# A change to a kernel

A Trainium2 kernel in Tile. Each change is traced through the code before it is run; then its result is given, and at the end why.

## The reference

~~~python
import numpy as np
def setup_inputs():
    batch, c_in, h, w, c_out, k = 16, 64, 64, 64, 64, 3
    return {
        "x": np.random.randn(batch, c_in, h, w).astype(np.float32),
        "weight": np.random.randn(c_out, c_in, k, k).astype(np.float32) * 0.1,
        "residual": np.random.randn(batch, c_out, h, w).astype(np.float32),
    }
def reference(x: np.ndarray, weight: np.ndarray, residual: np.ndarray) -> np.ndarray:
    batch, c_in, h, w = x.shape
    c_out, _, k, _ = weight.shape
    pad = k // 2
    x_pad = np.pad(x, ((0, 0), (0, 0), (pad, pad), (pad, pad)), mode='constant')
    output = np.zeros((batch, c_out, h, w), dtype=np.float32)
    for b in range(batch):
        for co in range(c_out):
            for ci in range(c_in):
                for kh in range(k):
                    for kw in range(k):
                        output[b, co] += weight[co, ci, kh, kw] * x_pad[b, ci, kh:kh+h, kw:kw+w]
    return (output + residual).astype(np.float32)
import numpy as _np_drawn
_drawn = setup_inputs
def setup_inputs():
    _np_drawn.random.seed(180759298)
    return _drawn()
~~~

## The kernel

This version passes the check below.

~~~python
import copy
from contextlib import ExitStack
import concourse.bass as bass
import concourse.tile as tile
from concourse import bass_utils, mybir
from concourse._compat import with_exitstack
FP32 = mybir.dt.float32
BF16 = mybir.dt.bfloat16
ADD = mybir.AluOpType.add
PE = mybir.EngineType.PE
@with_exitstack
def kernel_body(
    ctx: ExitStack,
    tc: tile.TileContext,
    x: bass.AP,
    weight: bass.AP,
    residual: bass.AP,
    out: bass.AP,
):
    nc = tc.nc
    B, C, H, W = x.shape
    CO = weight.shape[0]
    K = weight.shape[2]
    assert C == 64 and CO == 64 and K == 3 and H == 64 and W == 64 and B == 16
    NPIX = H * W
    NPAIR = B // 2
    J = H // 2
    JC = 8
    NCHUNK = J // JC
    NXR = 3
    NXP = 4
    NEARLY = 5
    res_bc = residual.rearrange("b c h w -> (b c) (h w)")
    out_bc = out.rearrange("b c h w -> (b c) (h w)")
    x_bc = x.rearrange("b c h w -> (b c) (h w)")
    w_flat = weight.rearrange("co ci kh kw -> co (ci kh kw)")
    pool = ctx.enter_context(tc.tile_pool(name="pool", bufs=1))
    psum = ctx.enter_context(tc.tile_pool(name="psum", bufs=1, space=bass.MemoryType.PSUM))
    ident = pool.tile([64, 64], FP32)
    ro = [pool.tile([128, NPIX], FP32, name=f"ro{p}") for p in range(NPAIR)]
    xr = [nc.alloc_sbuf_tensor(f"xr{i}", [128, NPIX], FP32) for i in range(NXR)]
    xp = [pool.tile([128, J + 1, W], BF16, name=f"xp{i}") for i in range(NXP)]
    wraw = nc.alloc_sbuf_tensor("wraw", [64, 576], FP32)
    wl = pool.tile([128, 2, 3, 2, 64], BF16)
    ps = [psum.tile([128, NCHUNK, JC, W], FP32, name=f"ps{i}") for i in range(2)]
    sem = lambda name: tc.alloc_semaphore(name)
    s_w = sem("s_w")
    s_x = [sem(f"s_x{i}") for i in range(NXR)]
    s_r = [sem(f"s_r{p}") for p in range(NPAIR)]
    s_out = sem("s_out")
    s_id = sem("s_id")
    s_wt = sem("s_wt")
    s_half = sem("s_half")
    s_pack = sem("s_pack")
    s_bank = sem("s_bank")
    s_conv = sem("s_conv")
    s_add = sem("s_add")
    def load_x(p):
        return nc.sync.dma_start(out=xr[p % NXR][:, :], in_=x_bc[128 * p : 128 * p + 128, :]).then_inc(s_x[p % NXR], 16)
    def load_ro(p):
        nc.sync.dma_start(out=ro[p][:, :], in_=res_bc[128 * p : 128 * p + 128, :]).then_inc(s_r[p], 16)
    def store(p):
        return nc.sync.dma_start(out=out_bc[128 * p : 128 * p + 128, :], in_=ro[p][:, :])
    def matmul(out_, lhsT, rhs, start, stop, ldweights):
        e = nc.tensor
        if ldweights:
            return e.matmul(out=out_, lhsT=lhsT, rhs=rhs, start=start, stop=stop, skip_group_check=True)
        return e.add_instruction(
            mybir.InstMatmult(
                name=nc.get_next_instruction_name(),
                engine=PE,
                ins=[e.lower_ap(rhs), e.lower_ap(lhsT)],
                outs=[e.lower_ap(out_)],
                start_tensor_calc=start,
                stop_tensor_calc=stop,
                tile_size=(128, 128),
                tile_position=(0, 0),
                bass_skip_group_check=True,
                ldweights=False,
            )
        )
    def to_the_front(dma):
        def fixed(ap):
            t = ap.bass_ap.tensor.name
            return mybir.PhysicalAccessPattern(
                ap=ap.ap, offset=ap.bass_ap.offset, dtype=ap.dtype, memref=t, memsetref=t + "_set", bass_ap=ap.bass_ap
            )
        front = nc.main_func.blocks[0].instructions
        here = nc.cur_bb.bb.instructions
        ins = here.pop()
        assert ins.name == dma.ins.name
        at = next(
            i for i, e in enumerate(front) if e.engine == mybir.EngineType.SP and isinstance(e, mybir.InstDrain)
        )
        front.insert(at, copy.replace(ins, ins=[fixed(a) for a in ins.ins], outs=[fixed(a) for a in ins.outs]))
    with tc.tile_critical(no_gpsimd_drain=True):
        for p in range(NPAIR):
            if p >= NXR:
                nc.sync.wait_ge(s_half, 2 * (p - NXR) + 3)
            i = load_x(p)
            if p == 0:
                to_the_front(i)
            load_ro(p)
        for p in range(NEARLY):
            nc.sync.wait_ge(s_add, 2 * p + 3)
            store(p).then_inc(s_out, 16)
        nc.gpsimd.memset(ident[:, :], 0.0).then_inc(s_id, 1)
        nc.gpsimd.wait_ge(s_id, 1)
        nc.gpsimd.affine_select(
            out=ident[:, :],
            in_=ident[:, :],
            compare_op=mybir.AluOpType.not_equal,
            fill=1.0,
            base=0,
            pattern=[[-1, 64]],
            channel_multiplier=1,
        ).then_inc(s_id, 1)
        for t in xp:
            nc.gpsimd.memset(t[0:64, 0, :], 0.0).then_inc(s_id, 1)
            nc.gpsimd.memset(t[64:128, J, :], 0.0).then_inc(s_id, 1)
        nc.gpsimd.memset(wl[0:64, 0, :, 1, :], 0.0).then_inc(s_id, 1)
        nc.gpsimd.memset(wl[64:128, 1, :, 0, :], 0.0).then_inc(s_id, 1)
        nc.scalar.dma_start(out=wraw[:, :], in_=w_flat[:, :]).then_inc(s_w, 16)
        for n in range(B):
            p, im = divmod(n, 2)
            hp = slice(64 * im, 64 * im + 64)
            x4 = xr[p % NXR].rearrange("q (j two w) -> q j two w", two=2, w=W)
            t = xp[n % NXP]
            if im == 0:
                nc.scalar.wait_ge(s_x[p % NXR], 16 * (p // NXR + 1))
            i = nc.scalar.copy(out=t[64:128, 0:J, :], in_=x4[hp, :, 0, :])
            i.then_inc(s_half, 1)
            if n >= NXP:
                i._wait_ge(s_conv, n - NXP + 1)
            nc.scalar.copy(out=t[0:64, 1 : J + 1, :], in_=x4[hp, :, 1, :]).then_inc(s_pack, 1)
        nc.vector.wait_ge(s_wt, 1)
        tpf = ps[0].rearrange("p c j w -> p (c j) w")
        blocks = ((0, 0, 0, 0), (1, 0, 0, 1), (1, 0, 1, 0), (0, 1, 0, 2), (0, 1, 1, 1), (1, 1, 1, 2))
        for half, d, par, kh in blocks:
            hp = slice(64 * half, 64 * half + 64)
            i = nc.vector.tensor_copy(out=wl[hp, d, :, par, :], in_=tpf[0:64, 3 * kh : 3 * kh + 3, :])
        i.then_inc(s_bank, 2)
        for n in range(B):
            p, im = divmod(n, 2)
            hp = slice(64 * im, 64 * im + 64)
            o4 = ro[p].rearrange("q (j two w) -> q j two w", two=2, w=W)
            psj = ps[n % 2].rearrange("q c j w -> q (c j) w")
            if im == 0:
                nc.vector.wait_ge(s_r[p], 16)
            for par in range(2):
                i = nc.vector.tensor_tensor(
                    out=o4[hp, :, par, :], in0=psj[64 * par : 64 * par + 64, :, :], in1=o4[hp, :, par, :], op=ADD
                )
                if par == 0:
                    i._wait_ge(s_conv, n + 1)
                i.then_inc(s_add if par == 0 or n == B - 1 else s_bank, 1)
        nc.tensor.wait_ge(s_id, 4 + 2 * NXP)
        nc.tensor.wait_ge(s_w, 16)
        wraw3 = wraw.rearrange("p (ci t) -> p ci t", t=9)
        for t in range(9):
            i = nc.tensor.transpose(out=ps[0][0:64, t // 8, t % 8, :], in_=wraw3[:, :, t], identity=ident[:, :])
        i.then_inc(s_wt, 1)
        with nc.Fori(0, B // NXP, 1, engines=[PE]):
            for n in range(NXP):
                nc.tensor.wait_ge(s_bank, 1).then_inc(s_bank, -1)
                nc.tensor.wait_ge(s_pack, 1).then_inc(s_pack, -1)
                order = [(1, 0), (1, 1), (0, 0), (0, 1), (2, 0), (2, 1)]
                for i, (kw, d) in enumerate(order):
                    xlo, xhi = max(0, 1 - kw), min(W, W + 1 - kw)
                    for c in range(NCHUNK):
                        j0 = JC * c
                        m = matmul(
                            ps[n % 2][:, c, :, xlo:xhi],
                            wl[:, d, kw, :, :].rearrange("q r c -> q (r c)"),
                            xp[n][:, j0 + d : j0 + d + JC, xlo + kw - 1 : xhi + kw - 1],
                            i == 0,
                            i == len(order) - 1,
                            c == 0,
                        )
                m.then_inc(s_conv, 1)
    for p in range(NEARLY, NPAIR):
        store(p)
    with tc.tile_critical(sync_engine=mybir.EngineType.Pool, no_gpsimd_drain=True):
        nc.gpsimd.wait_ge(s_out, 16 * NEARLY)
_INS = ['x', 'weight', 'residual']
_OUTS = [((16, 64, 64, 64), 'float32')]
def kernel(**inputs):
    import numpy as _np
    import concourse.bacc as _bacc
    import concourse.tile as _tile
    from concourse import mybir as _mybir
    from concourse.bass_utils import run_bass_kernel_spmd as _run
    nc = _bacc.Bacc("TRN2", target_bir_lowering=False, num_devices=1)
    arrays, args = {}, []
    for name in _INS:
        a = _np.ascontiguousarray(inputs[name])
        if a.dtype.kind in "iu":
            a = a.astype(_np.int64)
        arrays[f"in_{name}_dram"] = a
        args.append(nc.dram_tensor(f"in_{name}_dram", a.shape, _mybir.dt.from_np(a.dtype), kind="ExternalInput").ap())
    for i, (shape, dtype) in enumerate(_OUTS):
        dt = _mybir.dt.from_np(_np.dtype(dtype))
        args.append(nc.dram_tensor(f"out_{i}_dram", shape, dt, kind="ExternalOutput").ap())
    with _tile.TileContext(nc) as tc:
        kernel_body(tc, *args)
    r = _run(nc, [arrays], core_ids=[0])
    got = tuple(r.results[0][f"out_{i}_dram"] for i in range(len(_OUTS)))
    return got[0]
~~~

## The check

Each version is built for the chip and then run in the instruction-level simulator with its race detector on. The run must end, and the outputs must be finite and agree with the reference within bounds. A version can fail by a data race, a semaphore race, a deadlock, NaN or inf, wrong values, a read of memory that it has not written, or a refusal by the build. The simulator fills memory that was never written with NaN and refuses most reads of bytes that still belong to an earlier tile. Tile gives a tile its slot at its first write; tiles of one tag take their slots in the order in which the code first writes them, while other ready work may be reordered; a deadlock over slots is found when the kernel is built. The race detector takes semaphore waits and drains, with what follows from them, as order. Queue order serves between TensorE's matmuls and transposes, except in the row-tile case below; on another engine it does not order a compute instruction's write after an earlier compute instruction's read, whatever the distance. It also counts as data races, when nothing orders them, two engines on one PSUM bank and 32-partition quadrant, reads included; two matmuls from different row tiles of one tiling mode into one bank and quadrant; and two Pool instructions in which different Q7 cores both read or both write the same 16 partitions, the cores being counted from each operand's start partition. A wait on an engine's compute instruction covers its earlier compute instructions. Most reads of SBUF or PSUM bytes last written under another tensor's name are refused, padding included.

## Change 1, to the kernel above

~~~diff
--- before.py
+++ after.py
@@ -33,14 +33,14 @@
     res_bc = residual.rearrange("b c h w -> (b c) (h w)")
     out_bc = out.rearrange("b c h w -> (b c) (h w)")
     x_bc = x.rearrange("b c h w -> (b c) (h w)")
-    w_flat = weight.rearrange("co ci kh kw -> co (ci kh kw)")
+    w_rows = weight.rearrange("co (h ci) kh kw -> (co h) (ci kh kw)", h=2)
     pool = ctx.enter_context(tc.tile_pool(name="pool", bufs=1))
     psum = ctx.enter_context(tc.tile_pool(name="psum", bufs=1, space=bass.MemoryType.PSUM))
-    ident = pool.tile([64, 64], FP32)
+    ident = pool.tile([128, 128], FP32)
     ro = [pool.tile([128, NPIX], FP32, name=f"ro{p}") for p in range(NPAIR)]
     xr = [nc.alloc_sbuf_tensor(f"xr{i}", [128, NPIX], FP32) for i in range(NXR)]
     xp = [pool.tile([128, J + 1, W], BF16, name=f"xp{i}") for i in range(NXP)]
-    wraw = nc.alloc_sbuf_tensor("wraw", [64, 576], FP32)
+    wraw = nc.alloc_sbuf_tensor("wraw", [128, 288], FP32)
     wl = pool.tile([128, 2, 3, 2, 64], BF16)
     ps = [psum.tile([128, NCHUNK, JC, W], FP32, name=f"ps{i}") for i in range(2)]
     sem = lambda name: tc.alloc_semaphore(name)
@@ -55,8 +55,10 @@
     s_bank = sem("s_bank")
     s_conv = sem("s_conv")
     s_add = sem("s_add")
-    def load_x(p):
-        return nc.sync.dma_start(out=xr[p % NXR][:, :], in_=x_bc[128 * p : 128 * p + 128, :]).then_inc(s_x[p % NXR], 16)
+    def load_x(p, engine=nc.sync, cols=slice(0, NPIX)):
+        return engine.dma_start(out=xr[p % NXR][:, cols], in_=x_bc[128 * p : 128 * p + 128, cols]).then_inc(
+            s_x[p % NXR], 16
+        )
     def load_ro(p):
         nc.sync.dma_start(out=ro[p][:, :], in_=res_bc[128 * p : 128 * p + 128, :]).then_inc(s_r[p], 16)
     def store(p):
@@ -90,16 +92,22 @@
         ins = here.pop()
         assert ins.name == dma.ins.name
         at = next(
-            i for i, e in enumerate(front) if e.engine == mybir.EngineType.SP and isinstance(e, mybir.InstDrain)
+            i for i, e in enumerate(front) if e.engine == ins.engine and isinstance(e, mybir.InstDrain)
         )
         front.insert(at, copy.replace(ins, ins=[fixed(a) for a in ins.ins], outs=[fixed(a) for a in ins.outs]))
+    blocks = ((0, 0, 0, 0), (1, 0, 0, 1), (1, 0, 1, 0), (0, 1, 0, 2), (0, 1, 1, 1), (1, 1, 1, 2))
+    tp = ps[0].rearrange("p c j w -> p (c j w)")[:, 0 : 9 * 128].rearrange("p (t co h) -> p t co h", co=64, h=2)
+    def weight_block(h, half, d, par, kh):
+        at = 64 * half + 32 * h
+        return dict(out=wl[at : at + 32, d, :, par, :], in_=tp[0:32, 3 * kh : 3 * kh + 3, :, h])
     with tc.tile_critical(no_gpsimd_drain=True):
         for p in range(NPAIR):
             if p >= NXR:
                 nc.sync.wait_ge(s_half, 2 * (p - NXR) + 3)
-            i = load_x(p)
             if p == 0:
-                to_the_front(i)
+                to_the_front(load_x(p, cols=slice(0, NPIX // 2)))
+            else:
+                load_x(p)
             load_ro(p)
         for p in range(NEARLY):
             nc.sync.wait_ge(s_add, 2 * p + 3)
@@ -112,34 +120,42 @@
             compare_op=mybir.AluOpType.not_equal,
             fill=1.0,
             base=0,
-            pattern=[[-1, 64]],
+            pattern=[[-1, 128]],
             channel_multiplier=1,
         ).then_inc(s_id, 1)
+        nc.gpsimd.wait_ge(s_id, 2)
         for t in xp:
             nc.gpsimd.memset(t[0:64, 0, :], 0.0).then_inc(s_id, 1)
             nc.gpsimd.memset(t[64:128, J, :], 0.0).then_inc(s_id, 1)
         nc.gpsimd.memset(wl[0:64, 0, :, 1, :], 0.0).then_inc(s_id, 1)
         nc.gpsimd.memset(wl[64:128, 1, :, 0, :], 0.0).then_inc(s_id, 1)
-        nc.scalar.dma_start(out=wraw[:, :], in_=w_flat[:, :]).then_inc(s_w, 16)
+        to_the_front(load_x(0, nc.scalar, slice(NPIX // 2, NPIX)))
+        nc.scalar.dma_start(out=wraw[:, :], in_=w_rows[:, :]).then_inc(s_w, 16)
         for n in range(B):
             p, im = divmod(n, 2)
             hp = slice(64 * im, 64 * im + 64)
             x4 = xr[p % NXR].rearrange("q (j two w) -> q j two w", two=2, w=W)
             t = xp[n % NXP]
             if im == 0:
-                nc.scalar.wait_ge(s_x[p % NXR], 16 * (p // NXR + 1))
+                nc.scalar.wait_ge(s_x[p % NXR], 16 * (p // NXR + 1 + (p % NXR == 0)))
             i = nc.scalar.copy(out=t[64:128, 0:J, :], in_=x4[hp, :, 0, :])
             i.then_inc(s_half, 1)
             if n >= NXP:
                 i._wait_ge(s_conv, n - NXP + 1)
             nc.scalar.copy(out=t[0:64, 1 : J + 1, :], in_=x4[hp, :, 1, :]).then_inc(s_pack, 1)
+            if n == 0:
+                nc.scalar.wait_ge(s_wt, 1)
+                for b in blocks[3:]:
+                    for h in range(2):
+                        i = nc.scalar.copy(**weight_block(h, *b))
+                i.then_inc(s_wt, 1)
         nc.vector.wait_ge(s_wt, 1)
-        tpf = ps[0].rearrange("p c j w -> p (c j) w")
-        blocks = ((0, 0, 0, 0), (1, 0, 0, 1), (1, 0, 1, 0), (0, 1, 0, 2), (0, 1, 1, 1), (1, 1, 1, 2))
-        for half, d, par, kh in blocks:
-            hp = slice(64 * half, 64 * half + 64)
-            i = nc.vector.tensor_copy(out=wl[hp, d, :, par, :], in_=tpf[0:64, 3 * kh : 3 * kh + 3, :])
-        i.then_inc(s_bank, 2)
+        for k, b in enumerate(blocks[:3]):
+            for h in range(2):
+                i = nc.vector.tensor_copy(**weight_block(h, *b))
+                if k == h == 0:
+                    i.then_inc(s_bank, 2)
+        i.then_inc(s_wt, 1)
         for n in range(B):
             p, im = divmod(n, 2)
             hp = slice(64 * im, 64 * im + 64)
@@ -157,9 +173,13 @@
         nc.tensor.wait_ge(s_id, 4 + 2 * NXP)
         nc.tensor.wait_ge(s_w, 16)
         wraw3 = wraw.rearrange("p (ci t) -> p ci t", t=9)
+        tpf = ps[0].rearrange("p c j w -> p (c j w)")
         for t in range(9):
-            i = nc.tensor.transpose(out=ps[0][0:64, t // 8, t % 8, :], in_=wraw3[:, :, t], identity=ident[:, :])
+            i = nc.tensor.transpose(
+                out=tpf[0:32, 128 * t : 128 * t + 128], in_=wraw3[:, :, t], identity=ident[:, :]
+            )
         i.then_inc(s_wt, 1)
+        nc.tensor.wait_ge(s_wt, 3)
         with nc.Fori(0, B // NXP, 1, engines=[PE]):
             for n in range(NXP):
                 nc.tensor.wait_ge(s_bank, 1).then_inc(s_bank, -1)
~~~

### Trace

1. Hunks in order.
- `w_rows`: weight viewed as [128, 288], row `2*co + h`. `ident` becomes [128,128], `wraw` [128,288].
- `load_x` takes an engine and a column slice; still +16 on `s_x[p % NXR]`.
- `to_the_front` looks for the drain of `ins.engine`. New `tp` (a view of `ps[0]`, first 1152 fp32, `t co h`) and `weight_block`. The sync load for p = 0 covers columns 0..2047 only.
- `pattern=[[-1, 128]]`; a new `nc.gpsimd.wait_ge(s_id, 2)`.
- ScalarE issues the load of `xr0` columns 2048..4095, moved to the front; the `s_x` wait value changes; after image 0 ScalarE waits `s_wt >= 1`, copies `blocks[3:]` out of `ps[0]` and adds 1 to `s_wt`.
- VectorE copies `blocks[:3]`; `s_bank` +2 moves to its first copy; +1 on `s_wt` at its last.
- Transposes write `tpf[0:32, 128*t : 128*t+128]`; TensorE then waits `s_wt >= 3`.

2. Weight values. Row `2*co + h` of `wraw` holds ci = 32h..32h+31 with 9 taps each, 288 elements. `wraw3[:, :, t]` is [128, 32]; its transpose is [32, 128] with column `2*co + h`, which matches `"p (t co h) -> p t co h"`. `weight_block` writes `wl[at : at + 32]` with `at = 64 * half + 32 * h`, so ci = 32h + ci' lands in partition 64·half + ci. Starts are 0, 32, 64, 96. Shapes are [32, 3, 64] on both sides. The six blocks and the two memsets cover all eight (half, d, par) cells of `wl`. Input is fp32 PSUM, output bf16 SBUF, legal for both engines. The layout is right.

3. Transpose banks. Tap t occupies fp32 columns 128t..128t+127, and a bank holds 512. Taps 0–3 fall in bank 0, taps 4–7 in bank 1, tap 8 in bank 2 of `ps[0]`. No transpose crosses a bank. All have 128 input rows, so one row tile, and all write partitions 0–31, quadrant 0. Columns 0..1151 are all written before `i.then_inc(s_wt, 1)`, and the Trainium skill (TensorE: Matmul & The Clock Gate) has matmuls completing in program order, so the last increment covers all nine.

4. `s_x[0]`. Two half loads give 32. For p = 0 the wait is 16·(0+1+1) = 32, which needs both halves in full. p = 3: 16·(1+1+1) = 48, after one more load; p = 6: 16·(2+1+1) = 64. For p = 1: 16; p = 7: 16·3 = 48. Could the p = 3 load feed the wait for 32? It follows `nc.sync.wait_ge(s_half, 3)`, whose increments come from ScalarE copies behind that wait, so no. The halves write disjoint columns. Whether the front block holds an Activation `InstDrain` for `next(...)` to find is not in the printed lines.

5. `s_id`. Increments: memset 1, `affine_select` 1, 2·4 = 8 for `xp`, 2 for `wl`, total 12 = `4 + 2 * NXP`. The new wait for 2 adds no increment and is met by the two instructions above it. It orders the 128-partition `affine_select` before the memsets that start at partition 64. Those memsets among themselves: `t[0:64]` and `t[64:128]` touch different partitions, counted cores 0–3 from each start, so no 16 partitions are written by different cores between them.

6. `s_wt`. It goes 0 → 1 at the last transpose. ScalarE and VectorE each wait `>= 1`; their own increments come after those waits, so only TensorE can meet them. TensorE's wait for 3 needs all three increments. Cycle? The transposes need only `s_id` and `s_w`; the `wraw` DMA is issued on ScalarE before its image loop. ScalarE reaches its wait after image 0, which needs only `s_x[0]`. No deadlock.

7. Early `s_bank` +2. It now fires after VectorE's first copy. Could the conv matmuls overwrite `ps[0]` or read `wl` too soon? `nc.tensor.wait_ge(s_wt, 3)` stands before the loop and covers the last copy of both engines, hence the earlier ones. That line also orders the +2 before the first `wait_ge(s_bank, 1)`. Token count: 2 plus 15 from the adds (n = 0..14) against 16 consumed, unchanged by the diff. Closed by the wait for 3.

8. The two readers of `ps[0]`. Reads are `tp[0:32, 3*kh : 3*kh+3, :, h]`, always quadrant 0. kh = 0 is taps 0–2, bank 0. kh = 1 is taps 3–5, banks 0 and 1. kh = 2 is taps 6–8, banks 1 and 2.
- VectorE, `blocks[:3]`: kh = 0, 1, 0, so banks {0}, {0,1}, {0}.
- ScalarE, `blocks[3:]`: kh = 2, 1, 2, so banks {1,2}, {0,1}, {1,2}.
Both engines read bank 0 and bank 1 in quadrant 0. For example VectorE's `(1, 0, 0, 1)` and ScalarE's `(0, 1, 1, 1)` read the very same taps 3–5.

9. Does anything order them? ScalarE's copies follow `nc.scalar.wait_ge(s_wt, 1)`, `s_x[0] >= 32` and nothing else; its first wait on `s_conv` comes at n = 4, later. VectorE's copies follow `nc.vector.wait_ge(s_wt, 1)` only. Both waits are met by the same TensorE increment. ScalarE never waits on `s_bank`, and neither engine waits for `s_wt >= 2`. The code is inside `tc.tile_critical`, where the semaphores are written by hand. The Trainium skill (PSUM — Partial Sum Buffer) says two engines on one bank and quadrant collide even when both only read and even at disjoint columns, and the check counts that as a data race, reads included. ScalarE's image 0 copies may delay it in time, but a delay is no semaphore wait or drain. The suspicion stands: an unordered pair of engines on banks 0 and 1, quadrant 0.

10. Remaining places. ScalarE's new writes to `wl` go to d = 1 cells (half 0 par 0, half 0 par 1, half 1 par 1), distinct from VectorE's d = 0 cells and from the memset of `wl[64:128, 1, :, 0, :]`. Its neighbours on ScalarE write `xp[0]` and `xp[1]`, different tensors. The `s_half` and `s_pack` counts are unchanged. `ident` grows to 512 bytes a partition and `wraw` shrinks from 2304 to 1152, so SBUF use falls.

11. Weighing. Indices, shapes, semaphore totals and liveness all close. The one fault that follows from the printed lines is step 9: ScalarE and VectorE read the same PSUM banks and quadrant with no order on any schedule, right after the transposes and before any conv matmul. A build refusal around the moved ScalarE DMA is possible but rests on unprinted builder code. The forecast is a data race, a PSUM bank conflict on `ps[0]`.

Verdict before the run: it fails with a data race (chance of passing: 6 in 100).

### Result

The version failed with a data race.

~~~text
PsumBankConflict: PSUM bank conflict (core 0): DVE READ(ps0_75) and the earlier Activation READ(ps0_75) both use PSUM bank 0, partitions 0-31, and nothing orders them: the earlier instruction is Activation instruction #8 and engine DVE is only synchronized with Activation instructions through #1.
Prior Instruction I-135 : ACT TensorCopy out=[dt.bfloat16@wl_74_set+25024:[[768, 32], [128, 3], [1, 64]]] in=[dt.float32@ps0_75_set+385:[[2048, 32], [2, 192]]] 
Current Instruction I-176 : DVE TensorCopy out=[dt.bfloat16@wl_74_set:[[768, 32], [128, 3], [1, 64]]] in=[dt.float32@ps0_75_set:[[2048, 32], [2, 192]]]  update:S[s_bank]+=2
~~~

## Trying a fix

Step 9 found this: the message pairs I-135, an Activation read of `ps0_75` from offset 385, with I-176, the DVE read carrying `s_bank` += 2, in bank 0, partitions 0-31. A repair must order all reads; VectorE's existing `s_wt` increment lets ScalarE wait for 2.

~~~diff
--- before.py
+++ after.py
@@ -145,5 +145,5 @@
             nc.scalar.copy(out=t[0:64, 1 : J + 1, :], in_=x4[hp, :, 1, :]).then_inc(s_pack, 1)
             if n == 0:
-                nc.scalar.wait_ge(s_wt, 1)
+                nc.scalar.wait_ge(s_wt, 2)
                 for b in blocks[3:]:
                     for h in range(2):
~~~

A count of 2 needs the last transpose and VectorE's last weight copy, because ScalarE's own increment follows its wait. All six VectorE reads then precede ScalarE's six. VectorE still needs only 1, so no cycle appears, and TensorE's wait for 3 still covers both. Later ScalarE work reads no PSUM. The remaining risk is a fault that this one hid, around the moved half load or the larger transposes; it looks small. Chance of passing: 90 in 100.

The patched version passed the check.

The run confirms that the conflict is gone and that no other fault appears; the patched version was not run on a chip. The patch cures the fault. It gives up any overlap of ScalarE's weight copies with VectorE's, though the work stays split. "A repair must order all reads" is too strong: only reads that share a bank need order. The tap layout `128 * t` is one part of that: with a bank for each `kh`, only the `kh` = 1 reads, which both engines make, would still need an order.

## Why change 1 failed

The check's rule decides the case: two engines on one PSUM bank and quadrant race unless something orders them, reads included. Disjoint columns do not help. Before the change only VectorE read the transposed weights, so one engine held `ps[0]` between the transposes and the convolution.

A chip would meet the fault whenever reads of one bank and quadrant by the two engines overlap in time (not run): the Trainium skill (PSUM — Partial Sum Buffer) measured a collision error and mostly wrong data for such reader pairs, disjoint columns included.

The trace in hindsight. Steps 8 and 9 decided it and hold. The example in step 8, VectorE's `(1, 0, 0, 1)` against ScalarE's `(0, 1, 1, 1)`, is also unordered, but the message names VectorE's `(0, 0, 0, 0)` on bank 0, the disjoint-column case of step 9. Steps 4 and 11 left open, on unprinted lines, whether `to_the_front` finds an Activation `InstDrain`; the version built and ran, which settles it. The trace named no second fault, and the patched version showed none.

To carry over. When PSUM evacuation is split between ScalarE and VectorE under hand-written semaphores, convert each engine's read range to banks (512 fp32 columns) and 32-partition quadrants. Where both touch one bank and quadrant, those accesses need an order by semaphore waits or drains, direct or through a third engine, even for reads of disjoint columns.
